# A change to a kernel

A Trainium2 kernel in raw Bass. Each change is traced through the code before it is run; then its result is given, and at the end why.

## The inputs

From the reference program:

~~~python
D_MODEL = 2048
BATCH = 1
SEQ = 256
DEPTH = 2
HEAD_DIM = 128
ATTN_WIDTH = D_MODEL // 2
N_Q_HEADS = ATTN_WIDTH // HEAD_DIM
N_KV_HEADS = max(1, N_Q_HEADS // 4)
GQA_GROUP = N_Q_HEADS // N_KV_HEADS
KV_WIDTH = N_KV_HEADS * HEAD_DIM
WINDOW = 128
BLOCK = 128
GMLP_WIDTH = D_MODEL - ATTN_WIDTH
GMLP_HEAD_DIM = 128
N_GMLP_HEADS = GMLP_WIDTH // GMLP_HEAD_DIM
CHUNK = 128
IN_WIDTH = ATTN_WIDTH + 2 * KV_WIDTH + 2 * GMLP_WIDTH
D_FF = 5632
CONV_WIDTH = 3
ROPE_THETA = 10000.0
EPS = 1e-6
MASK_VALUE = -1e30
DEPTH_2 = 1
CTX_LEN = 256
GRID_W = 64
N_MOD = 6
D_MIX = D_MODEL
HY_W = D_MIX // 2
HY_GROUPS = 8
HY_ORDER = 2
HY_PROJ = (HY_ORDER + 1) * HY_W
HY_CONV = 3
HY_POS_EMB = 33
HY_FILT_H = 64
HY_TARGET = 1e-2
HY_FAST = 0.3
HY_SLOW = 1.5
SSD_W = D_MIX - HY_W
SSD_HEADDIM = 64
SSD_HEADS = SSD_W // SSD_HEADDIM
SSD_GROUPS = 2
SSD_HPG = SSD_HEADS // SSD_GROUPS
SSD_STATE = 128
SSD_CONV = 3
SSD_CHUNK = 128
SSD_XBC = SSD_W + 2 * SSD_GROUPS * SSD_STATE
def setup_inputs(seed=0):
    out = dict(first_inputs(seed))
    for name, value in second_inputs(seed + 1).items():
        if name != "x":
            out[name + "_2"] = value
    return out
def setup_inputs(seed=0):
    import zlib
    import numpy as np
    out = dict(_drawn_inputs(seed))
    spreads = {}
    factors = {'norm1_g': 3.058,
     'q_norm_g': 8.0,
     'k_norm_g': 8.0,
     'sink': 8.0,
     'sgu_ln_g': 8.0,
     'sgu_ln_b': 8.0,
     'b_s': 7.067,
     'attn_out_g': 5.664,
     'sgu_out_g': 5.943,
     'norm2_g': 5.311,
     'conv_b': 8.0,
     'ctx_2': 6.403,
     'c_ctx_2': 8.0,
     'norm1_w_2': 11.172,
     'hy_conv_b_2': 37.171,
     'filt_freq_2': 2.672,
     'hy_norm_w_2': 56.856,
     'ssd_conv_b_2': 64.0,
     'ssd_d_2': 64.0,
     'ssd_norm_w_2': 56.0,
     'norm2_w_2': 11.215}
    for name, (base, spread) in spreads.items():
        noise = np.random.default_rng([zlib.crc32(name.encode()), seed]).standard_normal(out[name].shape)
        drawn = base * np.exp(spread * noise) if base else spread * noise
        out[name] = jnp.asarray(drawn.astype(out[name].dtype))
    for name, factor in factors.items():
        out[name] = (out[name] * factor).astype(out[name].dtype)
    return out
~~~

## The kernel

This version passes the check below. Parts that the changes do not touch are left out, as marked.

~~~python
import math
import numpy as np
D, TOK, TT, P = 2048, 256, 2, 128
KT = D // P
CH = 512
NS = 4
HD, NQ, NKV = 128, 8, 2
DFF = 5632
FT = DFF // P
NPAIR = DFF // CH
EPS = 1e-6
HYW = SSW = 1024
HY_EMB, HY_HID = 33, 64
NH, PH = 16, 64
# ... lines 15 to 43 left out
def program(nc, t, out):
# ... lines 45 to 57 left out
    def sbt(name, shape, dtype=F32, at=None):
        return sb(name, shape, dtype, at)[0]
    x_sb = sbt("x_sb", [P, TT, D])
    raw, lo, hi, at_raw, at_hi = [], [], [], [], []
    for s in range(NS):
        r, at = sb(f"w_raw{s}", [P, 4, CH])
# ... lines 64 to 66 left out
        r, at = sb(f"w_hi{s}", [P, 4, CH], F32R)
        hi.append(r)
        at_hi.append(at)
    ident = sbt("ident_sb", [P, P])
# ... lines 71 to 97 left out
    dt_b = sbt("dt_b", [P, 32], at=at_band + 1280)
# ... lines 99 to 173 left out
    at = lambda kb: U + int(kb * 1024)
    in_f = sbt("in_f", [P, KT, TOK], at=at(16))
    hc_h = sbt("hc_h", [P, KT, TOK], F32R, at(64))
    hc_f = sbt("hc_f", [P, KT, TOK], at=at(48))
    hc_l = sbt("hc_l", [P, KT, TOK], F32R, at(48))
# ... lines 179 to 188 left out
    hy = [sbt(f"hy{i}", [P, TT, HYW], at=at(64 + 8 * i)) for i in range(3)]
    xs = [sbt(f"xs_{n}", [P, TT, SSW], at=at(88 + 8 * i)) for i, n in enumerate(("x", "ctx"))]
    zg = sbt("zg", [P, TT, SSW], at=at(96))
    states = sbt("states", [P, 2, SSW], at=at(104))
    bcT = sbt("bcT", [P, 4, TOK], at=at(48))
    b_ctx = sbt("b_ctx", [P, TT, TOK], at=at(52))
# ... lines 195 to 200 stand in the diff
    dlh = [sbt(f"dlh{i}", [P, 2, 3 * P], at=at(3 * i)) for i in range(2)]
    decays = [sbt(f"decays{i}", [P, 2, 3 * P], at=at(6 + 3 * i)) for i in range(2)]
    cbm = sbt("cbm", [P, 2, 2, 3 * P], at=at(12))
    h_sum = sbt("h_sum", [P, TT, HYW], at=at(0))
    h_0 = sbt("h_0", [P, TT, HYW], at=at(8))
    h_1 = sbt("h_1", [P, TT, HYW], at=at(16))
# ... lines 207 to 219 left out
    hid_h = sbt("hid_h", [P, KT, TOK], F32R, at(32))
    hid_l = sbt("hid_l", [P, KT, TOK], F32R, at(48))
# ... lines 222 to 230 left out
    ps = lambda n: nc.alloc_psum_tensor(n, [P, CH], F32)
    acc = [[ps(f"acc{p}{i}") for i in range(TT)] for p in range(2)]
    tb = [ps(f"turn{i}") for i in range(2)]
    side = [ps("side0"), ps("side1")]
    sem = nc.alloc_semaphore
    w_loaded = [[sem(f"w_loaded{s}_{h}") for h in range(2)] for s in range(NS)]
    w_hi = [[sem(f"w_hi{s}_{h}") for h in range(2)] for s in range(NS)]
    w_lo = [[sem(f"w_lo{s}_{h}") for h in range(2)] for s in range(NS)]
    w_free = [[sem(f"w_free{s}_{h}") for h in range(2)] for s in range(NS)]
    acc_free = [sem(f"acc_free{p}") for p in range(2)]
    t_full = [sem(f"t_full{b}") for b in range(2)]
    t_free = [sem(f"t_free{b}") for b in range(2)]
    x_loaded, consts, staged_in, params = sem("x_loaded"), sem("consts"), sem("staged_in"), sem("params")
    cond_s, staged_clear, one_s = sem("cond_s"), sem("staged_clear"), sem("one_s")
    ctx_n, gate_full, gate_rows = sem("ctx_n"), sem("gate_full"), sem("gate_rows")
    x_sq = sem("x_sq")
    stat, rstd = sem("stat"), sem("rstd")
    xn_ready, part_hi = sem("xn_ready"), sem("part_hi")
    roped_s, smax, expd, pT_s = sem("roped_s"), sem("smax"), sem("expd"), sem("pT_s")
    vn_s, gated_s, half_sq, half_s = sem("vn_s"), sem("gated_s"), sem("half_sq"), sem("half_s")
    wsT_s, qkT_s, attn_s = sem("wsT_s"), sem("qkT_s"), sem("attn_s")
    conv_id, silu_s, act_s = sem("conv_id"), sem("silu_s"), sem("act_s")
    ah_s, al_s = sem("ah_s"), sem("al_s")
    ada_sums = sem("ada_sums")
    ada_post, ada_mod = sem("ada_post"), sem("ada_mod")
    stored = sem("stored")
    staged2, params2, ctx_in, ssd_in, filt_in = sem("staged2"), sem("params2"), sem("ctx_in"), sem("ssd_in"), sem("filt_in")
    idft_in, fnorm_in, x_up = sem("idft_in"), sem("fnorm_in"), sem("x_up")
    decay_in, fw3_in = sem("decay_in"), sem("fw3_in")
# ... lines 260 to 265 stand in the diff
    side_free = [sem(f"side_free{b}") for b in range(2)]
    gate2_s, ssd_sq, mix_s = sem("gate2_s"), sem("ssd_sq"), sem("mix_s")
    sin_arg, sin_s, filt_s, filtered = sem("sin_arg"), sem("sin_s"), sem("filt_s"), sem("filtered")
    abs_s = sem("abs_s")
    yf_s, conv_s, gdiag_s = sem("yf_s"), sem("conv_s"), sem("gdiag_s")
    hid_hi, hid_sq, final_s = sem("hid_hi"), sem("hid_sq"), sem("final_s")
    IN_ORDER = [["p0", "p1", "p2", "p3"]] * 7
# ... lines 273 to 285 left out
    def halves(slots, first):
        return {i: (first + k // 2, k % 2) for k, i in enumerate(slots)}
# ... lines 288 to 292 left out
    DN_KT = [8, 9, 0, 1, 2, 3, 4, 5, 6, 7, 10]
    ADA_LAYER, ADA_SINGLE, ADA_UP = 9, 2, 4
    ADA_BLOCK, ADA_GATE = 18, 20
    ADA_BOTH = 8
    UP_L = len(UP_ORDER)
    PRODUCT_AT, ADA_AT, UP_AT, at_ = {}, {}, [], 0
# ... lines 299 to 341 left out
        count, last = {"in": (4, 7), "o": (16, 1), "dn": (DN, 4)}[stage]
# ... lines 343 to 372 left out
    DT = 3
    SHARED = 4
    FIRST = [0, 4, 8, 12] + [13 + 5 * c for c in range(8)]
# ... lines 376 to 399 left out
    def pieces_of(j):
        return [(FIRST[j] + i, q) for i, q in enumerate([0] if j == DT else range(4) if j < SHARED else (0, 1, None, 2, 3))]
    def ring(n, q=0):
        return n % NS, q * (MLP_L // NS) + (R2 + n // NS)
# ... lines 404 to 411 left out
    for n in list(range(3)) + list(HY_CH):
        streams = "xc" if n < 3 else "x"
        order += [("F", n, s, u) for s in streams for u in range(tiles_of((n, s)) // 2)]
        order += ["f1"] if n == 6 else []
        order += [("B", n, s, u) for s in streams for u in range(back_units((n, s)))]
# ... lines 417 to 420 left out
    UNITS = numbered(order, UL + 2)
# ... lines 422 to 424 left out
    for n in range(SHARED):
        uses[0].append(("in", n, "c"))
        uses[1].append(("in", n, "x"))
    for n in range(SHARED, 12):
# ... lines 429 to 438 left out
        for c in range(2):
            for p in range(2):
                uses[p].append(("Z", o, c, p))
    for c in range(4):
        uses[c % 2].append(("out", c))
    USES = {u: (p, counts[p] + i) for p in range(2) for i, u in enumerate(uses[p])}
# ... lines 445 to 451 stand in the diff
    w1_b, w2_b = t["w_mlp1_2"][0], t["w_mlp2_2"][0]
    V_N1, V_N2, V_HY, V_SSD, V_CB, V_CW = 0, 16, 32, 40, 48, 84
    def dt_view(w, h):
        return w[:, 2 * h, 0:256].rearrange("p (k n) -> p k n", n=32)
    def conv_buffers(n, s):
        return (yB["xc".index(s)], cvB["xc".index(s)]) if n < 3 else (yC[n % 2], cvC[n % 2])
    def conv_dest(n, s, i):
        if n < 2:
            return xs["xc".index(s)][:, i, n * CH:(n + 1) * CH]
        return hy[(n - SHARED) // 2][:, i, (n % 2) * CH:(n % 2 + 1) * CH]
# ... lines 462 to 464 left out
    def _(sp):
        def piece(src, s, r, n=4):
            for h in range(2):
                ks = slice(2 * h, min(2 * h + 2, n))
                sp.wait_ge(w_free[s][h], r)
                sp.dma_start(raw[s][:, ks], src[:, ks]).then_inc(w_loaded[s][h], 16)
        sp.dma_start(x_sb[:], t["x"][0].rearrange("(t p) d -> p t d", p=P)).then_inc(x_loaded, 16)
        for dst, name in ((ident, "ident"), (cos, "cos"), (sin, "sin"), (band, "band")):
# ... lines 473 to 501 left out
        for l in range(2):
            def ada_load(a):
                piece(rows(w_ada2, a % 4 * CH, 4, (l * ADA_LAYER + a // 4) * CH), *place(ADA_AT[l, a]))
            for c, col in enumerate(IN_COLS):
# ... lines 506 to 511 left out
                if c == 0:
                    for dst, src in (
                        (gqk[:, 0], t["q_norm_g"][ds(l, 1)]), (gqk[:, 1], t["k_norm_g"][ds(l, 1)]),
                    ):
                        sp.dma_start(dst, src.rearrange("o (h d) -> o h d", h=2).to_broadcast([P, 2, 64])).then_inc(params, 16)
                    for dst, name, n in ((sink, "sink", NQ), (ln_g, "sgu_ln_g", 1024), (ln_b, "sgu_ln_b", 1024)):
                        sp.dma_start(dst[:], t[name][ds(l, 1)].to_broadcast([P, n])).then_inc(params, 16)
# ... lines 519 to 554 left out
        sp.dma_start(dt_b[:], t["dt_bias_2"].rearrange("o d h -> o (d h)").to_broadcast([P, 32])).then_inc(params2, 16)
        sp.dma_start(a_log[:], t["a_log_2"].rearrange("o d h -> o (d h)").to_broadcast([P, 32])).then_inc(params2, 16)
        sp.dma_start(d_res[:], t["ssd_d_2"].to_broadcast([P, NH])).then_inc(params2, 16)
# ... lines 558 to 563 left out
        for j, (col, _, _) in enumerate(CHUNKS):
            if j == DT:
                s, r = ring(FIRST[j])
                for h in range(2):
                    sp.wait_ge(w_free[s][h], r)
                    sp.dma_start(dt_view(raw[s], h), w_in_b[h * D // 2:(h + 1) * D // 2, col:col + 32].rearrange("(k p) n -> p k n", p=P)).then_inc(w_loaded[s][h], 16)
# ... lines 570 to 587 left out
        for h in range(2):
            sp.wait_ge(w_free[ring(OUT0 + 2)[0]][h], ring(OUT0 + 2)[1])
        sp.dma_start(hy_b[:], t["hy_bias_2"].rearrange("o a n -> o (a n)").to_broadcast([P, 2 * HYW]).rearrange("p (a n) -> p a n", a=2)).then_inc(idft_in, 16)
        for h in range(2):
            sp.wait_ge(w_free[ring(OUT0 + 3)[0]][h], ring(OUT0 + 3)[1])
# ... lines 593 to 597 left out
        for n in range(2, 16):
            out_piece(n)
            if n == 8:
                sp.dma_start(f_norm[:], t["final_norm_w_2"].rearrange("(o n) -> o n", o=1).to_broadcast([P, D])).then_inc(fnorm_in, 16)
# ... lines 602 to 619 left out
    def _(pool):
# ... lines 621 to 644 left out
    def _(act_):
        def split_hi(s, r, n=4):
            for h in range(2):
                ks = slice(2 * h, min(2 * h + 2, n))
# ... lines 649 to 707 left out
        for l in range(2):
# ... lines 709 to 725 left out
            for c in range(7):
# ... lines 727 to 766 left out
                p, _ = ACC[l, "in", c]
                sl, r = product_place(l, "in", c, 3)
# ... lines 769 to 771 left out
                for i in range(TT):
# ... lines 773 to 778 left out
                    else:
                        dst = gv if c < 5 else gu
                        o = CH * ((c - 3) % 2)
                        nc.scalar.activation(dst[:, i, o:o + CH], src[:], ACT.Gelu_apprx_tanh, scale=root).then_inc(acc_free[p], 1)
# ... lines 783 to 810 left out
            def gate_values(sl, r):
                act_.wait_ge(w_free[sl][1], r + 1)
                for k in range(TT):
                    nc.scalar.activation(y[1][:, k], acc[l][k][:], ACT.Copy, scale=x_rstd[:, k:k + 1]).then_inc(acc_free[l], 1)
            def up_pair(j, before, off, rb, i, q0, total):
# ... lines 816 to 818 left out
                def product_done(n):
                    sl, r = up_place(off, rb, f"p{n}")
                    act_.wait_ge(w_free[sl][1], r + 1)
# ... lines 822 to 833 left out
                for k in range(TT):
                    nc.scalar.activation(y[0][:, k], acc[1 - l][k][:], ACT.Copy, scale=x_rstd[:, k:k + 1]).then_inc(acc_free[1 - l], 1)
# ... lines 836 to 844 left out
            def act_hi(i):
                ks = slice(4 * DN_KT[i], 4 * DN_KT[i] + 4)
                nc.scalar.activation(ah[:, ks], act[:, ks], ACT.Copy).then_inc(ah_s, 1)
# ... lines 848 to 874 left out
        def split_hi2(n, q=0):
            s, r = ring(n, q)
            for h in range(2):
                act_.wait_ge(w_loaded[s][h], r * 16)
                v = (lambda w: dt_view(w, h)) if n == FIRST[DT] else lambda w: w[:, 2 * h:2 * h + 2]
                nc.scalar.activation(v(hi[s]), v(raw[s]), ACT.Copy).then_inc(w_hi[s][h], 1)
# ... lines 881 to 894 left out
        def back2(n, s):
            for i in range(back_units((n, s))):
# ... lines 897 to 900 left out
                else:
                    nc.scalar.activation(conv_dest(n, s, i), tb[b][:], ACT.Silu if n < 3 else ACT.Copy).then_inc(t_free[b], 1)
        split_hi2(2)
        act_.wait_ge(rstd, 18)
        nc.scalar.activation(x_n[:, 0], x_sb[:, 0], ACT.Copy, scale=x_rstd[:, 0:1]).then_inc(xn_ready, 1)
        split_hi2(3)
        whole_hi([("x", i) for i in range(8)], in_f, in_h, 0)
        for j in range(12):
            for n, s in pieces_of(j):
                if n + 2 not in ADA2 and n + 2 >= NS:
                    split_hi2(n + 2)
                if s is None:
                    continue
                if j in (1, 2):
                    (centre2, back2)[s // 2](j - 1, "xc"[s % 2])
                if j > SHARED and j <= SHARED + 6 and s % 2 == 0:
                    (centre2, back2)[s // 2](j - 1, "x")
                if j == SHARED and s < 2:
                    centre2(2, "xc"[s])
                if (j, s) == (SHARED, 1):
# ... lines 921 to 924 left out
                if (j, s) == (SHARED, 2):
# ... lines 926 to 929 left out
                if (j, s) == (SHARED, 3):
                    back2(2, "c")
                if (j, s) == (SHARED + 1, 1):
                    act_.wait_ge(side_full[0], SIDE[0]["cum"] + 1)
                    nc.scalar.activation(dt_cum[:].rearrange("p t h -> p (t h)"), side[0][:, 0:P], ACT.Exp).then_inc(side_free[0], 1)
                if j == SHARED + 2 and s % 2 == 1:
                    for g in range(2):
                        act_.wait_ge(side_full[g], SIDE[g]["state", s // 2] + 1)
                        nc.scalar.activation(states[:, s // 2, g * CH:(g + 1) * CH], side[g][:], ACT.Copy).then_inc(side_free[g], 1)
                if (j, s) in ((SHARED + 3, 2), (SHARED + 4, 0)):
# ... lines 940 to 948 stand in the diff
                for i in range(TT):
                    if j >= SHARED + 6:
                        o = (j - SHARED - 6) * CH
                        a = nc.scalar.activation(zg[:, i, o:o + CH], acc[p][i][:], ACT.Silu)
                    else:
                        cols = 256 if (j, st_) == (2, "c") else CH
                        a = nc.scalar.activation(conv_buffers(j, st_)[0][:, i, 0:cols], acc[p][i][:, 0:cols], ACT.Copy)
                a.then_inc(acc_free[p], 1)
# ... lines 957 to 971 left out
        for o in range(2):
            for i in range(4):
                d, ch = i // 2, slice(i % 2 * CH, (i % 2 + 1) * CH)
                p, k = USES["h", o, i]
                act_.wait_ge(acc_free[p], k + 1)
                if i == 0 and o > 0:
                    act_.wait_ge(side_full[1], SIDE[1]["norm", o - 1] + 1)
                nc.scalar.activation(h_abs[d][:, :, ch], (h_0, h_1)[d][:, :, ch], ACT.Abs).then_inc(abs_s, 1)
        for i in range(4):
# ... lines 981 to 985 left out
            nc.scalar.activation(g_rows[0][:, i * CH:(i + 1) * CH], tb[b][:], ACT.Copy).then_inc(t_free[b], 1)
# ... lines 987 to 1007 left out
        def hidden(q, last):
            kq = q * 4 if last else act_.snap(q * 4)
            xq = None if last else 0
            for n in range(32):
                if not (last and n >= 30):
                    s, r = ring(mlp_product(n + 2), q)
                    for h in range(2):
                        act_.wait_ge(w_loaded[s][h], r * 16)
                        nc.scalar.activation(hi[s][:, 2 * h:2 * h + 2], raw[s][:, 2 * h:2 * h + 2], ACT.Copy).then_inc(w_hi[s][h], 1)
                if n % NS == 1 and 1 <= n // NS <= 4:
                    c = n // NS - 1
                    for u in range(2):
                        act_.wait_ge(t_full[u], kq + (MLP_U + c))
                        nc.scalar.activation(hid_h[:, 4 * c + 2 * u:4 * c + 2 * u + 2].rearrange("p k n -> p (k n)"), tb[u][:], ACT.Copy).then_inc(hid_hi, 1)
                if n < 16 and n % NS == 3:
                    p = n // NS % 2
                    sl, r = ring(mlp_product(n), q)
                    act_.wait_ge(w_free[sl][1], r + 1)
                    for i in range(TT):
                        a = nc.scalar.activation(y2[p][:, i], acc[p][i][:], ACT.Relu)
                    a.then_inc(acc_free[p], 1)
# ... lines 1029 to 1036 left out
                if n == MLP_ROWS:
                    act_.wait_ge(gate_full, q + 1)
                    nc.scalar.activation(g_rows[1][:, ds(q * CH, CH)], side[1][:], ACT.Copy).then_inc(gate_rows, 1)
# ... lines 1040 to 1043 left out
    def _(dve):
        def split_lo(s, r, n=4):
            for h in range(2):
                ks = slice(2 * h, min(2 * h + 2, n))
                dve.wait_ge(w_hi[s][h], r)
                nc.vector.tensor_tensor(lo[s][:, ks], raw[s][:, ks], hi[s][:, ks].bitcast(F32), ALU.subtract).then_inc(w_lo[s][h], 1)
# ... lines 1050 to 1066 left out
        def modulate(i, both):
            dve.wait_ge(ada_post, i + 1)
            if both:
                nc.vector.tensor_tensor(mod[:, ds(i * 4, 4)], side[0][:, 0:8].rearrange("p (f c) -> p f c", c=2),
                                        b_ada[:, ds(i * 4, 4)].unsqueeze(2).to_broadcast([P, 4, 2]), ALU.add).then_inc(ada_mod, 1)
            else:
                nc.vector.tensor_tensor(mod[:, ds(i * 4, 4), 0], side[0][:, 0:4], b_ada[:, ds(i * 4, 4)], ALU.add).then_inc(ada_mod, 1)
        def add_to_x(l, stage, c, n):
            p, _ = ACC[l, stage, c]
            s, r = product_place(l, stage, 0 if stage == "o" else c, n)
            dve.wait_ge(w_free[s][1], r + 1)
            for i in range(TT):
                at = x_sb[:, i, ds(c * CH, CH)]
                nc.vector.tensor_tensor(at, at, acc[p][i][:], ALU.add).then_inc(acc_free[p], 1)
        nc.vector.memset(staged[:], 0.0).then_inc(staged_clear, 1)
        for s in range(NS):
            for h in range(2):
                dve.sem_inc(w_free[s][h], 1)
# ... lines 1085 to 1089 left out
        def whole(names, full, low, high, which, shift, kt0, done):
            def low_part(i):
                dve.wait_ge(part2_hi, done + i + 1)
# ... lines 1093 to 1138 left out
        def ada(l, a, half):
# ... lines 1140 to 1144 left out
        for l in range(2):
# ... lines 1146 to 1226 left out
            for c in range(7):
                for n in range(4):
# ... lines 1229 to 1293 left out
                    if (c, n) == (5, 3):
                        dve.drain()
                        nc.vector.tensor_tensor(gv[:], gv[:], ln_b[:].unsqueeze(1).to_broadcast([P, TT, 1024]), ALU.add).then_inc(vn_s, 1)
# ... lines 1297 to 1308 left out
            for n in range(16):
# ... lines 1310 to 1319 left out
                if n in (2, 3):
                    k0 = 8 + 4 * (n - 2)
# ... lines 1322 to 1373 left out
            def act_lo(i):
                ks = slice(4 * DN_KT[i], 4 * DN_KT[i] + 4)
                dve.wait_ge(ah_s, l * DN + i + 1)
                nc.vector.tensor_tensor(al[:, ks], act[:, ks], ah[:, ks].bitcast(F32), ALU.subtract).then_inc(al_s, 1)
# ... lines 1378 to 1406 left out
        def split_lo2(n):
            s, r = ring(n)
            for h in range(2):
                dve.wait_ge(w_hi[s][h], r)
                v = (lambda w: dt_view(w, h)) if n == FIRST[DT] else lambda w: w[:, 2 * h:2 * h + 2]
                nc.vector.tensor_tensor(v(lo[s]), v(raw[s]), v(hi[s]).bitcast(F32), ALU.subtract).then_inc(w_lo[s][h], 1)
        def diagonal(r):
            for i in range(TT):
                a = nc.vector.tensor_scalar(diag[:, i], ident[:], r[:, i:i + 1], None, ALU.mult)
# ... lines 1416 to 1423 left out
        def taps2(n, s):
# ... lines 1425 to 1427 left out
            for u in range(tiles_of((n, s)) // 2):
                b, _ = UNITS["F", n, s, u]
                dve.drain()
                dve.wait_ge(conv2_mid, mids + u + 1)
                for k in (0, 2):
                    for f in range(2 * u, 2 * u + 2):
                        h = tb[b][:, (f % 2) * TOK:(f % 2 + 1) * TOK].rearrange("p (a b) -> p a b", b=seg)
                        o = cv_[:, f].rearrange("p (a b) -> p a b", b=seg)
                        w = table2[:, V_CW + 36 * k + CHUNKS[n][1] + f:V_CW + 36 * k + CHUNKS[n][1] + f + 1]
                        o, h = (o[:, :, 1:seg], h[:, :, 0:seg - 1]) if k == 0 else (o[:, :, 0:seg - 1], h[:, :, 1:seg])
                        a = nc.vector.scalar_tensor_tensor(o, h, w, o, ALU.mult, ALU.add)
                    if k == 0:
# ... lines 1440 to 1453 stand in the diff
            dve.drain()
            nc.vector.tensor_tensor(dt_abs[:], dt_abs[:], dt_raw[:], ALU.max).then_inc(dt_abs_s, 1)
        def step_logs():
            dve.wait_ge(dt_exp_s, 1)
            nc.vector.tensor_scalar(dt_w[:], dt_exp[:], 2.0, None, ALU.add)
            dve.drain()
# ... lines 1460 to 1474 left out
            nc.vector.scalar_tensor_tensor(dt_da[:], dt_v[:], -1.0, a_log[:].unsqueeze(1).to_broadcast([P, 4, 32]), ALU.mult, ALU.mult).then_inc(da_s, 1)
        def by_head(x):
            return x.rearrange("p t (h w) -> p t h w", w=PH)
        def per_head(x):
            return x.unsqueeze(3).to_broadcast([P, TT, NH, PH])
# ... lines 1480 to 1503 left out
        def last_modulation(i):
            dve.wait_ge(side_full[0], SIDE[0]["ada", i] + 1)
            nc.vector.tensor_tensor(mod[:, 4 * i:4 * i + 4, 0], side[0][:, 0:4], b_ada[:, 4 * i:4 * i + 4], ALU.add).then_inc(side_free[0], 1)
        for j in range(12):
            for n, s in pieces_of(j):
                if n + 2 in ADA2:
                    i, q = ADA2[n + 2]
                    sl, r = ring(n + 2)
                    for h in range(2):
                        dve.wait_ge(w_loaded[sl][h], r * 16)
                        c_sums(ada_last[i - ADA_BLOCK], raw[sl][:, 2 * h:2 * h + 2], 4 * q + 2 * h, 2).then_inc(w_hi[sl][h], 1)
                        dve.drain().then_inc(w_lo[sl][h], 1)
                        dve.sem_inc(w_free[sl][h], 1)
                elif n + 2 >= NS:
                    split_lo2(n + 2)
                if s is None:
                    continue
                if (j, s) == (SHARED + 4, 3):
                    last_modulation(ADA_BLOCK)
                if (j, s) in ((SHARED + 3, 2), (SHARED + 4, 0)):
# ... lines 1524 to 1529 stand in the diff
                    step_logs()
                if SHARED < j <= SHARED + 6 and s == 0:
                    taps2(j - 1, "x")
                if (j, s) == (SHARED + 1, 3):
                    dve.wait_ge(side_free[0], SIDE[0]["cum"] + 1)
                    nc.vector.tensor_tensor(dt_wc[:, 0:2], dt_cum[:, 2:4], dt_v[:, 2:4], ALU.mult)
                    dve.drain()
                    for d in range(2):
                        nc.vector.tensor_tensor(by_head(xw[d]), by_head(xs[1]), per_head(dt_wc[:, 0:2, d * NH:(d + 1) * NH]), ALU.mult).then_inc(xw_s, 1)
                if (j, s) == (11, 1):
                    b, k = UNITS["B", 9, "x", 1]
                    dve.wait_ge(t_free[b], k + 1)
                    for d in range(2):
# ... lines 1543 to 1550 stand in the diff
        for g in range(2):
            dve.wait_ge(side_full[g], SIDE[g]["CB"] + 1)
            for d, blocks in enumerate((((0, 0, LE), (0, 1, None), (1, 1, LE)), ((1, 0, None), (1, 1, GE), (0, 0, GE)))):
                for n, (si, li, m) in enumerate(blocks):
                    o = cbm[:, g, d, n * P:(n + 1) * P]
                    src = side[g][:, si * TOK + li * P:si * TOK + (li + 1) * P]
                    if m is None:
# ... lines 1558 to 1560 left out
            a.then_inc(side_free[g], 1)
# ... lines 1562 to 1584 left out
        for g in range(2):
            for i in range(TT):
                ch = slice(g * CH, (g + 1) * CH)
                for d in range(2):
                    dve.wait_ge(side_full[d], SIDE[d]["off", g, i] + 1)
                    nc.vector.tensor_tensor(off_t[d][:].rearrange("p (h w) -> p h w", w=PH), side[d][:].rearrange("p (h w) -> p h w", w=PH),
                                            dt_cum[:, i, d * NH + 8 * g:d * NH + 8 * g + 8].unsqueeze(2).to_broadcast([P, 8, PH]), ALU.mult).then_inc(side_free[d], 1)
# ... lines 1592 to 1597 left out
            a.then_inc(acc_free[g], 1)
# ... lines 1599 to 1601 left out
        for o in range(2):
            for i in range(4):
                d, c = i // 2, i % 2
                p, _ = USES["h", o, i]
# ... lines 1606 to 1613 left out
                a.then_inc(acc_free[p], 1)
# ... lines 1615 to 1619 left out
            if o == 0:
# ... lines 1621 to 1624 left out
                nc.vector.tensor_tensor(y_groups, y_groups, rstd2[:, 0, 0:4].unsqueeze(2).to_broadcast([P, 4, CH]), ALU.mult).then_inc(mix_s, 1)
            for c in range(2):
                dve.wait_ge(side_full[c], SIDE[c]["norm", o] + 1)
            for c in range(2):
                nc.vector.tensor_scalar(r_norm[:, c * CH:(c + 1) * CH], side[c][:], EPS, None, ALU.add).then_inc(side_free[c], 1)
# ... lines 1630 to 1632 left out
            for c in range(2):
                ch = slice(c * CH, (c + 1) * CH)
                dve.wait_ge(filt_s, 6 * o + 4 + c + 1)
                for m in range(2):
                    for ft in range(TT):
                        a = nc.vector.tensor_tensor(K[o][m][:, ft, ch], acc[m][ft][:], r_norm[:, ch], ALU.mult)
                    a.then_inc(acc_free[m], 1)
        dve.drain()
        dve.wait_ge(idft_in, 32)
        for o in range(2):
            for c in range(2):
                ch = slice(c * CH, (c + 1) * CH)
                dve.wait_ge(filt_s, 12 + 2 * o + c + 1)
                for m, (zi, zj) in enumerate(((0, 1), (1, 0))):
                    for ft in range(TT):
                        nc.vector.tensor_tensor(Yf[c][m][:, ft], acc[zi][ft][:], K[o][0][:, ft, ch], ALU.mult)
                        a = nc.vector.tensor_tensor(Yt[ft][:], acc[zj][ft][:], K[o][1][:, ft, ch], ALU.mult)
                        if (m, ft) == (1, 1):
                            a.then_inc(acc_free[0], 1)
                            dve.sem_inc(acc_free[1], 1)
# ... lines 1653 to 1658 left out
            for c in range(2):
# ... lines 1660 to 1663 left out
                for i in range(TT):
                    dve.wait_ge(side_full[i], SIDE[i]["conv", o, c] + 1)
                    nc.vector.tensor_tensor(hy_t[:, i], hy_t[:, i], side[i][:], ALU.add).then_inc(side_free[i], 1)
# ... lines 1667 to 1674 left out
        def mix_low(m):
            name, kt0, col = (("ssd", 8, V_SSD), ("hy", 0, V_HY))[m]
            for i in range(4):
                b, _ = UNITS[name, i]
# ... lines 1679 to 1687 left out
        nc.vector.tensor_tensor(z_groups, z_groups, rstd2[:, 1].unsqueeze(2).to_broadcast([P, 16, P]), ALU.mult).then_inc(mix_s, 1)
# ... lines 1689 to 1691 left out
        def gated_add(g, p, c):
# ... lines 1693 to 1695 left out
            a.then_inc(acc_free[p], 1)
            dve.drain()
            nc.vector.tensor_tensor(x_sb[:, :, ch], x_sb[:, :, ch], res_t[p][:], ALU.add).then_inc(x_up, 1)
        for n in range(16):
            if n >= 2:
                split_lo2(OUT0 + n + 2)
            if n in OUT_LAST:
                sl, r = ring(OUT0 + n)
                dve.wait_ge(w_free[sl][1], r + 1)
# ... lines 1705 to 1709 left out
        def hidden(q, last):
            hq = 8 * q if last else dve.snap(q * 8)
            aq = 4 * q if last else dve.snap(q * 4)
            for n in range(32):
                if not (last and n >= 30):
                    s, r = ring(mlp_product(n + 2), q)
                    for h in range(2):
                        ks = slice(2 * h, 2 * h + 2)
# ... lines 1718 to 1726 left out
                if n % NS == 3:
                    c, p = n // NS % 4, n // NS % 2
                    if n >= 16:
                        sl, r = ring(mlp_product(n), q)
# ... lines 1731 to 1767 left out
    def _(pe):
# ... lines 1769 to 1829 left out
        for l in range(2):
# ... lines 1831 to 1865 left out
            def take_acc(stage, c):
                p, count = ACC[l, stage, c]
                pe.wait_ge(acc_free[p], count)
                return p
            def added(stage, c):
                p, count = ACC[l, stage, c]
                pe.wait_ge(acc_free[p], count + 2)
# ... lines 1873 to 1878 left out
            for c in range(7):
                p = take_acc("in", c)
                for s in range(NS):
# ... lines 1882 to 1884 left out
                    if (l, c, s) == (1, 0, 0):
                        pq, count = ACC[0, "dn", 3]
                        pe.wait_ge(acc_free[pq], count + 2)
# ... lines 1888 to 1945 left out
            def turn_chunk(j, c):
                pe.wait_ge(acc_free[(vp, gp)[c]], j * 2 + ((v_reads, g_reads)[c] + 2))
# ... lines 1948 to 1954 left out
            def up_pair(j, before, off, rb, i, q0, total):
                def up_product(n):
                    product((vp, gp)[n // 4], *up_place(off, rb, f"p{n}"), n2_high, n2_low, 4 * (n % 4), 0, KT - 1)
                pe.wait_ge(acc_free[vp], j * 2 + v_reads)
# ... lines 1959 to 1970 left out
                pe.wait_ge(acc_free[gp], j * 2 + g_reads)
# ... lines 1972 to 1998 left out
                        ada_total(total, total < ADA_BOTH)
                    if l == 1 and c == 3 and 6 <= i <= 9:
                        pe.wait_ge(ctx_n, 2)
                        for u in (2 * (i - 6), 2 * (i - 6) + 1):
                            turn2(("ctx", u), [ctx_sb[:, j, kt * P:(kt + 1) * P] for kt in (2 * u, 2 * u + 1) for j in range(TT)])
        def product2(n, k0, streams, q=0, first=0, final=KT - 1, frees=True):
# ... lines 2005 to 2017 stand in the diff
                            nc.tensor.matmul(o, h_[:, kt, tok], wh[:, k, 0:cols], start=(kt == first), stop=False)
                            nc.tensor.matmul(o, h_[:, kt, tok], wl[:, k, 0:cols], start=False, stop=False)
# ... lines 2020 to 2025 stand in the diff
            return p
        def read(use):
            p, k = USES[use]
            pe.wait_ge(acc_free[p], k + 1)
        def emptied(u):
            b, k = UNITS[u]
            pe.wait_ge(t_free[b], k + 1)
        def fill_side(b, use):
            k = SIDE[b][use]
            if k > 0:
                pe.wait_ge(side_free[b], k)
            return side[b]
# ... lines 2038 to 2044 left out
        def forward(n, s):
            read(("in", n, s))
# ... lines 2047 to 2059 left out
        def running_sums():
            o = fill_side(0, "cum")
            pe.wait_ge(da_s, 1)
            for m in range(2):
                near = ((LE, GE), (GT, LT))[m]
                for i in range(TT):
                    for d in range(2):
                        at_ = 64 * m + 32 * i + NH * d
# ... lines 2068 to 2070 left out
                        if other:
                            last = nc.tensor.matmul(o[:, at_:at_ + NH], masks[:, ONES], col(1 - i), start=False, stop=True)
            last.then_inc(side_full[0], 1)
        def end_states(d):
            pe.wait_ge(xw_s, d + 1)
            for g in range(2):
                o = fill_side(g, ("state", d))
                for i in range(TT):
                    last = nc.tensor.matmul(o[:], b_ctx[:, i, g * P:(g + 1) * P], xw[d][:, i, g * CH:(g + 1) * CH], start=(i == 0), stop=(i == 1))
                last.then_inc(side_full[g], 1)
        def last_total(i):
            sl, r = ring(max(n for n in ADA2 if ADA2[n][0] == i))
            o = fill_side(0, ("ada", i))
            pe.wait_ge(w_free[sl][1], r + 1)
            for f in range(4):
                last = nc.tensor.matmul(o[:, f:f + 1], ada_last[i - ADA_BLOCK][:, f * P:(f + 1) * P], one[:], start=True, stop=True)
            last.then_inc(side_full[0], 1)
        pe.wait_ge(ada_mod, 2 * ADA_LAYER + 1)
        for j in range(12):
            cols = CHUNKS[j][2]
            streams = [(take(("in", j, "x")), in_h, in_l, 32 if j == DT else CH)]
            if j < SHARED:
                streams.append((take(("in", j, "c")), hc_h, hc_l, cols))
            if j == 0:
                for n, s in pieces_of(j):
                    pe.wait_ge(part2_lo, 2 * s + 2)
                    product2(n, 4 * s, streams[1:], frees=False)
                    if s > 0:
                        turn_x2(2 * s - 2)
                        turn_x2(2 * s - 1)
            for n, s in pieces_of(j):
                if s is None:
# ... lines 2103 to 2109 stand in the diff
                if (j, s) == (SHARED + 4, 1):
                    last_total(ADA_BLOCK)
                if j in (1, 2):
                    (forward, backward)[s // 2](j - 1, "xc"[s % 2])
                if j == SHARED and s < 2:
                    forward(2, "xc"[s])
                if (j, s) == (SHARED, 3):
                    backward(2, "c")
                if SHARED < j <= SHARED + 6 and s % 2 == 0:
                    (forward, backward)[s // 2](j - 1, "x")
                if (j, s) == (SHARED + 1, 1):
                    running_sums()
                if j == SHARED + 2 and s % 2 == 1:
                    end_states(s // 2)
                if j == SHARED + 3 and s % 2 == 1:
# ... lines 2125 to 2132 left out
        last_total(ADA_BLOCK + 1)
        pe.wait_ge(bc_s, 1)
        for g in range(2):
            o = fill_side(g, "CB")
            for i in range(TT):
                last = nc.tensor.matmul(o[:, i * TOK:(i + 1) * TOK], bcT[:, g, i * P:(i + 1) * P], bcT[:, 2 + g], start=True, stop=True)
            last.then_inc(side_full[g], 1)
# ... lines 2140 to 2174 left out
        for g in range(2):
            for i in range(TT):
                for d in range(2):
                    o = fill_side(d, ("off", g, i))
                    nc.tensor.matmul(o[:], bcT[:, 2 + g, i * P:(i + 1) * P], states[:, d, g * CH:(g + 1) * CH], start=True, stop=True).then_inc(side_full[d], 1)
        pe.wait_ge(sin_s, 2)
        pe.wait_ge(fw3_in, 32)
        for o in range(2):
# ... lines 2183 to 2187 left out
            for d in range(2):
                for c in range(2):
# ... lines 2190 to 2193 left out
                    if d == 1:
                        last.then_inc(side_full[c], 1)
# ... lines 2196 to 2210 left out
        for o in range(2):
# ... lines 2212 to 2223 left out
            for c in range(2):
                pe.wait_ge(yf_s, 2 * o + c + 1)
                for i in range(TT):
# ... lines 2227 to 2230 left out
                    last.then_inc(side_full[i], 1)
# ... lines 2232 to 2251 left out
        def hidden(q, last_q):
            aq = 4 * q if last_q else pe.snap(q * 4)
            def turn_hidden(c):
                p = c % 2
                pe.wait_ge(hid_sq, aq + (c + 1))
                for u in range(2):
                    pe.wait_ge(t_free[u], aq + (MLP_U + c))
                    for f in range(2 * u, 2 * u + 2):
                        for i in range(TT):
                            at_ = (f % 2) * TOK + i * P
                            last = nc.tensor.transpose(tb[u][:, at_:at_ + P], y2[p][:, i, f * P:(f + 1) * P], ident[:])
                    last.then_inc(t_full[u], 1)
            for c in range(4):
                p = c % 2
                pe.wait_ge(acc_free[p], aq + (MLP_A[p] + c // 2))
# ... lines 2267 to 2310 left out
~~~

## The check

Each version is built for the chip and then run in the instruction-level simulator with its race detector on. The run must end, and the outputs must be finite and agree with the reference within bounds. A version can fail by a data race, a semaphore race, a deadlock, NaN or inf, wrong values, a read of memory that it has not written, or a refusal by the build. The simulator fills memory that was never written with NaN and refuses most reads of bytes that still belong to an earlier tile.

## Change 1, to the kernel above

~~~diff
--- before.py
+++ after.py
@@ -195,6 +195,7 @@
     dtn = [sbt(f"dt_{n}", [P, 4, 32], at=at(54 + i / 2)) for i, n in enumerate(
         ("raw", "abs", "exp", "w", "w2", "series", "relu", "dt", "da", "cum", "wc"))]
     dt_raw, dt_abs, dt_exp, dt_w, dt_w2, dt_q, dt_relu, dt_v, dt_da, dt_cum, dt_wc = dtn
+    dt_T = sbt("dt_T", [32, 2, TOK], at=at(80))
     xw = [sbt(f"xw{i}", [P, TT, SSW], at=at(72 + 8 * i)) for i in range(2)]
     xdt = [sbt(f"xdt{i}", [P, TT, SSW], at=at(32 + 8 * i)) for i in range(2)]
     off_t = [sbt(f"off_t{i}", [P, CH], at=at(60 + 2 * i)) for i in range(2)]
@@ -260,6 +261,7 @@
     mt_used, y_done = sem("mt_used"), sem("y_done")
     diag_s, part2_hi, part2_lo = sem("diag_s"), sem("part2_hi"), sem("part2_lo")
     conv2_mid, bc_s = sem("conv2_mid"), sem("bc_s")
+    dt_ctx_s = sem("dt_ctx_s")
     dt_abs_s, dt_exp_s, da_s, cum_s = sem("dt_abs_s"), sem("dt_exp_s"), sem("da_s"), sem("cum_s")
     xw_s, dlh_s, mt_s = sem("xw_s"), sem("dlh_s"), sem("mt_s")
     side_full = [sem(f"side_full{b}") for b in range(2)]
@@ -445,7 +447,7 @@
     MLP_A = [counts[p] + len(uses[p]) for p in range(2)]
     side_uses = [[], []]
     for b in range(2):
-        side_uses[b] += (["cum"], [])[b] + [("state", d) for d in range(2)] + ([("ada", ADA_BLOCK), ("ada", ADA_BLOCK + 1)], [])[b] + ["CB"] + [("off", g, i) for g in range(2) for i in range(TT)]
+        side_uses[b] += (["cum"], ["dt"])[b] + [("state", d) for d in range(2)] + ([("ada", ADA_BLOCK), ("ada", ADA_BLOCK + 1)], [])[b] + ["CB"] + [("off", g, i) for g in range(2) for i in range(TT)]
         side_uses[b] += [("norm", o) for o in range(2)] + [("conv", o, c) for o in range(2) for c in range(2)]
     SIDE = [{u: k for k, u in enumerate(side_uses[b])} for b in range(2)]
     w_in_b, w_out_b = t["w_in_2"][0], t["w_out_2"][0]
@@ -940,9 +942,15 @@
                     i = j - SHARED - 3
                     act_.wait_ge(sin_arg, i + 1)
                     nc.scalar.activation(hdn[i][:], hdn_a[:], ACT.Sin).then_inc(sin_s, 1)
+            sl, r = ring(pieces_of(j)[-1][0])
             if j == DT:
+                p, _ = USES["in", DT, "c"]
+                act_.wait_ge(dt_ctx_s, 1)
+                nc.scalar.activation(dt_T[:, 1], acc[p][0][0:32, 0:TOK], ACT.Copy).then_inc(acc_free[p], 1)
+                p, _ = USES["in", DT, "x"]
+                act_.wait_ge(w_free[sl][1], r + 1)
+                nc.scalar.activation(dt_T[:, 0], acc[p][0][0:32, 0:TOK], ACT.Copy).then_inc(acc_free[p], 1)
                 continue
-            sl, r = ring(pieces_of(j)[-1][0])
             act_.wait_ge(w_free[sl][1], r + 1)
             for st_ in ("xc" if j < SHARED else "x"):
                 p, k = USES["in", j, st_]
@@ -1440,14 +1448,10 @@
                         dve.drain()
                 a.then_inc(t_free[b], 1)
         def step_widths():
-            sl, r = ring(FIRST[DT])
             dve.wait_ge(params2, 64)
-            dve.wait_ge(w_free[sl][1], r + 1)
-            for m, s in enumerate("xc"):
-                p, _ = USES["in", DT, s]
-                for i in range(TT):
-                    a = nc.vector.tensor_tensor(dt_raw[:, 2 * m + i], acc[p][i][:, 0:32], dt_b[:], ALU.add)
-                a.then_inc(acc_free[p], 1)
+            dve.wait_ge(side_full[1], SIDE[1]["dt"] + 1)
+            nc.vector.tensor_tensor(dt_raw[:], side[1][:, 0:P].rearrange("p (t h) -> p t h", h=32),
+                                    dt_b[:].unsqueeze(1).to_broadcast([P, 4, 32]), ALU.add).then_inc(side_free[1], 1)
             dve.drain()
             nc.vector.tensor_scalar(dt_abs[:], dt_raw[:], -1.0, None, ALU.mult)
             nc.vector.tensor_scalar(dt_relu[:], dt_raw[:], 0.0, None, ALU.max)
@@ -1524,6 +1528,11 @@
                     sine_argument(j - SHARED - 3)
                 if j in (1, 2) and s < 2:
                     taps2(j - 1, "xc"[s])
+                if j == DT:
+                    sl, r = ring(FIRST[DT])
+                    dve.wait_ge(w_free[sl][1], r + 1)
+                if (j, s) == (SHARED, 1):
+                    step_widths()
                 if j == SHARED and s < 2:
                     taps2(2, "xc"[s])
                 if (j, s) == (SHARED, 3):
@@ -1543,8 +1552,6 @@
                         nc.vector.tensor_tensor(by_head(xdt[d]), by_head(xs[0]), per_head(dt_v[:, 0:2, d * NH:(d + 1) * NH]), ALU.mult)
                     nc.vector.tensor_tensor(by_head(xs[0]), by_head(xs[0]),
                                             d_res[:].unsqueeze(1).to_broadcast([P, TT, NH]).unsqueeze(3).to_broadcast([P, TT, NH, PH]), ALU.mult)
-            if j == DT:
-                step_widths()
         last_modulation(ADA_BLOCK + 1)
         block_scales((2,))
         LE, GT, ONES, LT, GE = range(5)
@@ -2005,13 +2012,10 @@
             s, r = ring(n, q)
             for h in range(2):
                 pe.wait_ge(w_lo[s][h], r)
-                if n == FIRST[DT]:
-                    wh, wl, ks = dt_view(hi[s], h), dt_view(lo[s], h), range(KT // 2)
-                else:
-                    wh, wl, ks = hi[s][:, 2 * h:2 * h + 2], lo[s][:, 2 * h:2 * h + 2], range(2)
+                wh, wl = hi[s][:, 2 * h:2 * h + 2], lo[s][:, 2 * h:2 * h + 2]
                 for p, h_, l_, cols in streams:
-                    for k in ks:
-                        kt = k0 + len(ks) * h + k
+                    for k in range(2):
+                        kt = k0 + 2 * h + k
                         for i in range(TT):
                             tok = slice(i * P, (i + 1) * P)
                             o = acc[p][i][:, 0:cols]
@@ -2020,6 +2024,30 @@
                             last = nc.tensor.matmul(o, l_[:, kt, tok], wh[:, k, 0:cols], start=False, stop=(kt == final))
                 if frees:
                     last.then_inc(w_free[s][h], 1)
+        def product_dt(n, streams):
+            s, r = ring(n)
+            for h in range(2):
+                pe.wait_ge(w_lo[s][h], r)
+                wh, wl = dt_view(hi[s], h), dt_view(lo[s], h)
+                for p, h_, l_, done in streams:
+                    o = acc[p][0][0:32, 0:TOK]
+                    for k in range(KT // 2):
+                        kt = KT // 2 * h + k
+                        nc.tensor.matmul(o, wh[:, k], h_[:, kt], start=(kt == 0), stop=False)
+                        nc.tensor.matmul(o, wl[:, k], h_[:, kt], start=False, stop=False)
+                        last = nc.tensor.matmul(o, wh[:, k], l_[:, kt], start=False, stop=(kt == KT - 1))
+                    if done is not None and h == 1:
+                        last.then_inc(done, 1)
+                last.then_inc(w_free[s][h], 1)
+        def turn_dt():
+            for s in "xc":
+                read(("in", DT, s))
+            o = fill_side(1, "dt")
+            for m in range(2):
+                for i in range(TT):
+                    at_ = 32 * (2 * m + i)
+                    last = nc.tensor.transpose(o[:, at_:at_ + 32], dt_T[:, m, i * P:(i + 1) * P], ident[0:32, 0:32])
+            last.then_inc(side_full[1], 1)
         def take(use):
             p, k = USES[use]
             pe.wait_ge(acc_free[p], k)
@@ -2103,7 +2131,12 @@
                     continue
                 if j == 0:
                     pe.wait_ge(part2_lo, 8 + 2 * s + 2)
+                if j == DT:
+                    product_dt(n, [(*streams[1][0:3], dt_ctx_s), (*streams[0][0:3], None)])
+                    continue
                 product2(n, 4 * s, streams[0:1] if j == 0 else streams)
+                if (j, s) == (SHARED, 0):
+                    turn_dt()
                 if (j, s) == (0, 0):
                     turn_x2(6)
                     turn_x2(7)
~~~

### Trace

1. Inventory, in diff order.
   - New SBUF tensor `dt_T` [32, 2, 256] F32 at `at(80)`, 2048 bytes per partition.
   - New semaphore `dt_ctx_s`.
   - `side_uses[1]` gains a first entry `"dt"`.
   - ACT: `sl, r` is computed earlier. At j == DT it copies acc[0][0] and acc[1][0] (rows 0:32) into `dt_T` and increments `acc_free`.
   - DVE: `step_widths` reads `side[1]` and increments `side_free[1]`. It moves from the end of j = 3 to (4, 1), and a `w_free` wait stays at j = 3.
   - PE: `product2` loses its dt branch. `product_dt` and `turn_dt` are new, called at j = 3 and (4, 0).

2. Shapes of `product_dt`. `dt_view(hi[s], h)` is [128, 8, 32], so `wh[:, k]` is [128, 32] stationary. `h_[:, kt]` is [128, 256] moving. The output is [32, 256] in `acc[p][0][0:32, 0:TOK]`, 1 KiB of one bank, start partition 0. SBUF operands and a PSUM output are what TensorE allows. The old operands are swapped, so the result is the transposed dt.

3. Terms and flags. Per kt: high·high, low weight·high, high weight·low, the same three products as before. h = 0 gives kt 0..7 and h = 1 gives kt 8..15. `start=(kt == 0)` is on the first matmul only, and stop is on the third at kt = 15. Could the c and x groups clear each other's written bits? c uses acc[0][0] and x uses acc[1][0], different banks, so neither clears the other.

4. Increments in `product_dt`. At h = 0, c then x run, and `last` is x's final matmul, incrementing `w_free[s][0]`. At h = 1, c's last matmul at kt = 15 increments `dt_ctx_s` to 1. x then runs and its last increments `w_free[s][1]`. By the Trainium skill's TensorE page matmuls complete in program order, so that last increment covers both streams and both weight parts.

5. ACT at j = 3. `pieces_of(3)` is [(12, 0)], so `sl, r` is `ring(12)`, equal to the former `ring(FIRST[DT])`. `act_.wait_ge(dt_ctx_s, 1)` guards the read of acc[0][0] while PE writes acc[1][0], another bank. `w_free[sl][1] >= r + 1` guards acc[1][0]. USES places c on p = 0 and x on p = 1. Each gets one increment, as the DVE gave before, so later `take` counts keep their values. Both this increment and the j = 2 one come from ACT in order.

6. `turn_dt`. `read` waits `acc_free[p] >= k + 1` for x and c, both attached to the ACT copies, so `dt_T` is written before PE reads it. Input is [32, 128], identity [32, 32], output [128, 32] in fp32. Column offsets are 0, 32 (x tokens), 64, 96 (ctx tokens). `dt_T[:, 0]` is x and `dt_T[:, 1]` is ctx. The DVE view gives t = 2m + i, matching the old `dt_raw[:, 2 * m + i]`. All 128 columns that DVE reads are written.

7. DVE operand check. `side[1][:, 0:P]` as [128, 4, 32] is the only PSUM input. `dt_b` is broadcast over t, and the output `dt_raw` is [128, 4, 32] in SBUF. This is legal, and the value is dt + bias, as before.

8. Side counts. SIDE[1] becomes dt 0, state 1 and 2, CB 3, off 4..7, then norm and conv. `fill_side(1, ("state", 0))` now waits `side_free[1] >= 1`. The only increment available then is DVE's from dt, because ACT's state copy follows that fill. Printed ACT and DVE readers that wait on `side_full` all use `SIDE[...]`, so they shift together. SIDE[0] is unchanged. The first side[1] use has k = 0, hence no wait, and is now at (4, 0) rather than (6, 1). Any earlier-layer use of side[1] is in omitted lines and no printed line shows one near this point.

9. Deadlock question at j = 4.
   - PE (4, 0): product of n = 13, `turn_dt` (needs the two ACT copies, which need only n = 12), then `forward(2, "x")`.
   - DVE (4, 0): `split_lo2(15)`, `taps2(2, "x")`. DVE (4, 1): `split_lo2(16)`, then `step_widths` waiting `side_full[1] >= 1`, posted at PE (4, 0).
   - ACT (4, 1): `split_hi2(16)`, `centre2(2, "c")`. It needs `forward(2, "c")`, whose tile is freed by `taps2(2, "x")`, already ahead on DVE.

   ACT lines 921 to 924 are left out. If they wait on `dt_abs_s`, DVE reaches it before `taps2(2, "c")`, so no printed edge closes a cycle.

10. The dt buffers sit at 54 KB and up, inside `hc_l` (48..64). PE reads `hc_l` until n = 12 is done. The retained DVE wait `w_free[sl][1] >= r + 1` at j = 3 precedes both `taps2(2, ...)` and `step_widths`, so the block removal does not lose that ordering. `params2 >= 64` still precedes the read of `dt_b`; `a_log` is read later, in `step_logs`.

11. Bytes of `dt_T`, 80..82 KB. `hc_h` ends at 80. `hy[2]` is 80..88, first written for n = 8 at j = 9. `xw[1]` is 80..88, written by DVE at (5, 3), after its wait on `side_free[0]` for cum. That follows `running_sums` on `da_s`, hence `step_widths`, hence `turn_dt`. `xs` begins at 88.
   The addresses of `yB` and `cvB` are in omitted lines 179 to 188. If `cvB["x"]` lay here, its n = 1 content is consumed by `backward(1, "x")` at (2, 2). Its n = 2 content is written by `centre2` only after `forward(2, "x")`, which PE issues after `turn_dt`. If `yB["x"]` lay here, its n = 2 values, written at the end of j = 2 and read at (4, 0), would be lost. The printed lines do not settle that.

12. Does PE's `continue` at j = 3 skip work? Printed calls after it test j in (1, 2), SHARED and above, or (0, 0); none matches j = 3. Lines 2125 to 2132 follow a test on SHARED + 3 and are not shown.

13. Dropping the branch in `product2`: n = 12 is now handled only by `product_dt`, and `range(2)` with `k0 + 2 * h + k` equals the old non-dt arithmetic.

14. Weighing. No printed line yields a fault: counts, shapes, layout and banks agree. The riskiest new access is ACT's write of `dt_T` at 80 KB. Its reuse by `xw[1]` is closed by the wait for cum in (5, 3), while the conv buffers' addresses remain unseen. Wrong values or a race from that overlap would be the main alternative. The forecast is that the version passes.

Verdict before the run: it passes the check (chance of passing: 72 in 100).

### Result

The version passed the check. It also gave the right result on a Trainium2 chip.

## Why change 1 passed

A near version failed with a data race:

~~~text
RaceCondition: Single-core race (core 0)
READ(hc_l_149) without proper synchronization with prior op WRITE(ada_last0_155) which is DVE instruction #1976, but this READ is only synchronized with DVE instructions through #1969.
[cut]
~~~

From that version to this one:

~~~diff
--- before.py
+++ after.py
@@ -1529,4 +1529,7 @@
                 if j in (1, 2) and s < 2:
                     taps2(j - 1, "xc"[s])
+                if j == DT:
+                    sl, r = ring(FIRST[DT])
+                    dve.wait_ge(w_free[sl][1], r + 1)
                 if (j, s) == (SHARED, 1):
                     step_widths()
~~~

The change moves `step_widths` from the end of j = 3 to (j, s) == (SHARED, 1). Its old first lines included `dve.wait_ge(w_free[sl][1], r + 1)` for piece 12. That wait also kept later DVE writes out of `hc_l`, which PE still reads for piece 12.

The first such write comes before (4, 1). At (4, 0), n = 13, DVE prepares piece 15. `pieces_of(4)` gives that piece s = None, so it is an `ADA2` piece (the table is left out), and DVE runs `c_sums(ada_last[...])`. Those lines wait only on `w_loaded`, so they say nothing about PE having finished `product_dt`.

The near version's message names exactly this: READ of `hc_l` against DVE's WRITE of `ada_last0`. So the two share bytes, though the address of `ada_last0` is not printed. The READ is likely a matmul of `product_dt`.

The restored `if j == DT:` wait puts DVE behind `last.then_inc(w_free[s][h], 1)` at h = 1. That increment sits on the last matmul of the piece, and matmuls complete in program order (the Trainium skill, "TensorE: Matmul & The Clock Gate"). In the passing kernel the same wait stood inside `step_widths`, called at j == DT.

The rule comes from the code and the message: a wait removed with moved work may protect other writes that follow it. This version also ran right on the chip.

The trace in hindsight. The forecast was right. Step 10 decided it: it found the retained DVE wait on `w_free` and the `hc_l` bytes, but tied them to the dt buffers and `taps2`. It missed the write at risk, `ada_last0`. `step_widths` was already ordered after piece 12 through `side_full[1]`.

Step 9 is false in "DVE (4, 0): `split_lo2(15)`". Piece 15 has s = None in `pieces_of(4)`; the eight None pieces fit two blocks of four quarters, and DVE runs `c_sums` into `ada_last[0]` there.

Step 9 on lines 921 to 924 and step 11 on `yB` and `cvB` rested on left-out lines. The pass settles both doubts for this version in the simulator, and the chip result was right.

To carry over. When work that begins with a semaphore wait is moved later on a queue, list every write on that queue between the old and new places, and check which of them used that wait to stay off bytes another engine still reads under another tensor's name.
